# A change to a kernel

A Trainium2 kernel in Tile for eight cores. Each change is traced through the code before it is run; then its result is given, and at the end why.

## The inputs

From the reference program:

~~~python
D_MODEL = 1024
BATCH = 1
SEQ = 1024
DEPTH = 1
CTX_LEN = 256
GRID_W = 64
EPS = 1e-6
N_MOD = 9
D_FF = 2816
DN_HEADS = 4
DN_DK = 128
DN_DV = 128
DN_WIDTH = DN_HEADS * DN_DV
DN_CONV = 5
DN_CHUNK = 64
AT_HEADS = 4
AT_KV_HEADS = 2
AT_GROUP = AT_HEADS // AT_KV_HEADS
AT_HD = 128
AT_WIDTH = AT_HEADS * AT_HD
ATT_SCALE = AT_HD ** -0.5
Q_BLOCK = 128
ROPE_AXIS_DIM = AT_HD // 2
ROPE_THETA = 10000.0
D_MIX = DN_WIDTH + AT_WIDTH
LEN_DN_QKV = 3 * DN_WIDTH
LEN_DN_Z = DN_WIDTH
LEN_DN_B = 2 * DN_HEADS
LEN_DN_A = 2 * DN_HEADS
LEN_AT_Q = AT_WIDTH
LEN_AT_K = AT_KV_HEADS * AT_HD
LEN_AT_V = AT_KV_HEADS * AT_HD
OFF_DN_QKV = 0
OFF_DN_Z = OFF_DN_QKV + LEN_DN_QKV
OFF_DN_B = OFF_DN_Z + LEN_DN_Z
OFF_DN_A = OFF_DN_B + LEN_DN_B
OFF_AT_Q = OFF_DN_A + LEN_DN_A
OFF_AT_K = OFF_AT_Q + LEN_AT_Q
OFF_AT_V = OFF_AT_K + LEN_AT_K
P_IN = OFF_AT_V + LEN_AT_V
kernel_name = "hybrid_deltanet_gqa_macaron_prefix_block"
~~~

The reference program's inputs, by name, type and shape, before any split over the cores:

~~~text
x: bfloat16 [1, 1024, 1024]
c: bfloat16 [1, 1024]
ctx: bfloat16 [1, 256, 1024]
c_ctx: bfloat16 [1024]
w_mod: bfloat16 [1, 1024, 9216]
b_mod: bfloat16 [1, 9216]
g_ffn1: bfloat16 [1, 1024]
ffn1_w1: bfloat16 [1, 1024, 2816]
ffn1_w3: bfloat16 [1, 1024, 2816]
ffn1_w2: bfloat16 [1, 2816, 1024]
g_mix: bfloat16 [1, 1024]
w_in: bfloat16 [1, 1024, 3088]
dn_conv: bfloat16 [1, 5, 1536]
dn_a_log: bfloat16 [1, 2, 4]
dn_dt_bias: bfloat16 [1, 2, 4]
dn_norm: bfloat16 [1, 128]
q_norm: bfloat16 [1, 128]
k_norm: bfloat16 [1, 128]
w_out: bfloat16 [1, 1024, 1024]
g_ffn2: bfloat16 [1, 1024]
ffn2_w1: bfloat16 [1, 1024, 2816]
ffn2_w3: bfloat16 [1, 1024, 2816]
ffn2_w2: bfloat16 [1, 2816, 1024]
g_final: bfloat16 [1024]
~~~

## The kernel

This version passes the check below. Parts that the changes do not touch are left out, as marked.

~~~python
import contextlib
import numpy as np
import ml_dtypes
from concourse import bass, mybir
from concourse.kernels.custom_comms import mesh
from concourse.replica_groups import get_hbm_peer
A = mybir.AluOpType
AF = mybir.ActivationFunctionType
BF = mybir.dt.bfloat16
F32 = mybir.dt.float32
G = [list(range(8))]
EPS = 1e-6
X = mybir.AxisListType.X
T = 168
NRING = 12
def input_shard_spec():
    return {}
def _tables():
    bf = ml_dtypes.bfloat16
    ident = np.eye(128, dtype=np.float32)
    rot = np.zeros((128, 128), np.float32)
    for i in range(64):
# ... lines 23 to 36 left out
    ang = np.concatenate([(tok // 64)[:, None] * freqs, (tok % 64)[:, None] * freqs], 1)
    ang = np.repeat(ang.astype(np.float32), 2, axis=1).T
    cs = np.zeros((8, 128, 2, 164), np.float32)
    sel = np.zeros((8, 16, 2), np.float32)
# ... lines 41 to 54 left out
def kernel(tc, ins, outs):
    nc = tc.nc
    V, S, P, GP = nc.vector, nc.scalar, nc.tensor, nc.gpsimd
# ... lines 58 to 61 left out
    EXPSET, SILUSET = "natural_log_exp_and_others", "silu_and_others"
    S.preload_act_table_set(EXPSET)
    pid = nc.partition_id()
    dirv = pid >> 2
    prv = (pid + 7) % 8
    nxt = (pid + 1) % 8
    hf = pid % 2
    par = nc.s_assert_within(pid + 1 - hf * 2, 0, 7, skip_runtime_bounds_check_because="pairs of even and odd cores")
    pprv = (par + 7) % 8
    pnxt = (par + 1) % 8
    es = contextlib.ExitStack()
    with es:
# ... lines 74 to 79 left out
        def st(shape, dt, name, tag=None):
            return sb.tile(shape, dt, name=name, tag=tag or name)
        def bank(dt=F32):
            n = 512 if dt == F32 else 1024
            return ps.tile([128, n], dt, tag="b", name="bank")
        def mm(out, lhsT, rhs, start=True, stop=True):
            P.matmul(out, lhsT=lhsT, rhs=rhs, start=start, stop=stop)
# ... lines 87 to 95 left out
        wmA = wr.tile([128, 8, 256], BF, tag="w", name="wmA")
        nc.sync.dma_start(out=vc[0:8, :], in_=ins["c"][0].rearrange("(k p) -> k p", p=128))
        nc.sync.dma_start(out=vc[8:16, :], in_=ins["c_ctx"][:].rearrange("(k p) -> k p", p=128))
        nc.sync.dma_start(out=const[:], in_=const_d[:, :])
        GP.dma_start(out=va[0:72, :], in_=ins["b_mod"][0].rearrange("(k p) -> k p", p=128))
        GP.dma_start(out=va[72:80, :], in_=ins["g_ffn1"][0].rearrange("(k p) -> k p", p=128))
        nc.sync.dma_start(out=xa[:, 0, :], in_=x0[bass.ds(pid * 128, 128), :])
        for (o, a, b_, c_) in ((0, pid, prv, nxt), (40, par, pprv, pnxt)):
            q = GP if o else nc.sync
            q.dma_start(out=xb[o:o + 2, :], in_=x0[bass.ds(b_ * 128 + 126, 2), :])
            q.dma_start(out=xb[o + 2:o + 4, :], in_=x0[bass.ds(c_ * 128, 2), :])
            q.dma_start(out=xb[o + 4:o + 6, :], in_=ctx0[bass.ds(b_ * 32 + 30, 2), :])
            q.dma_start(out=xb[o + 6:o + 38, :], in_=ctx0[bass.ds(a * 32, 32), :])
            q.dma_start(out=xb[o + 38:o + 40, :], in_=ctx0[bass.ds(c_ * 32, 2), :])
            if o == 0:
                nc.sync.dma_start(out=xa[:, 1, :], in_=x0[bass.ds(par * 128, 128), :])
                nc.sync.dma_start(out=wmA[:], in_=wmod[:, :, bass.ds(pid * 256, 256)])
        GP.dma_start(out=va[80:88, :], in_=ins["g_mix"][0].rearrange("(k p) -> k p", p=128))
        GP.dma_start(out=va[88:96, :], in_=ins["g_ffn2"][0].rearrange("(k p) -> k p", p=128))
        ones = st([128, 128], BF, "ones")
        onesD = st([128, 128], BF, "onesD")
# ... lines 117 to 127 left out
        def wait_held(i):
            if held[0] is not None:
                tc.add_manual_dep(i.ins, held[0].ins.name, mybir.DependencyInfo(
                    mybir.DependencyClass.Sync, mybir.DependencyReason.DATA), reason="behind the exchange")
        def load_cols(w, c0, n=256):
            t = wr.tile([128, 8, 256], BF, tag="w", name="w")
            wait_held(nc.sync.dma_start(out=t[:, :, 0:n], in_=w.rearrange("(k p) c -> p k c", p=128)[:, :, bass.ds(c0, n)]))
            return t
        def load_rows(w, r0, a=2):
            t = wr.tile([128, 2, 1024], BF, tag="w", name="wrow")
            wait_held(nc.sync.dma_start(out=t[:, 0:a, :], in_=w[bass.ds(r0, 128 * a), :].rearrange("(a p) c -> p a c", p=128)))
            return t
        w1, w3 = [], []
        for i in range(6):
# ... lines 142 to 144 left out
            if i == 1:
# ... lines 146 to 150 left out
                gfrow = st([128, 1024], BF, "gfrow")
                hp = st([128, 2], BF, "hp")
                al_f = ins["dn_a_log"][0].flatten()
                dt_f = ins["dn_dt_bias"][0].flatten()
                for o, i_ in ((vb[0:60, :], ins["dn_conv"][0].rearrange("t (k p) -> (t k) p", p=128)),
                              (vb[60:61, :], ins["dn_norm"][:, :]),
                              (vb[61:62, :], ins["q_norm"][:, :]),
                              (vb[62:63, :], ins["k_norm"][:, :]),
                              (dirc[:], dirs_d[bass.ds(pid, 1)].rearrange("a p f -> p (a f)")),
                              (cst[:], cs_d[bass.ds(pid, 1)].rearrange("a p f -> p (a f)")),
                              (dnrow[:], ins["dn_norm"][0].partition_broadcast(128)),
                              (gfrow[:], ins["g_final"][:].partition_broadcast(128)),
                              (hp[:, 0:1], al_f[bass.ds(pid, 1)].partition_broadcast(128)),
                              (hp[:, 1:2], dt_f[bass.ds(pid, 1)].partition_broadcast(128))):
                    nc.sync.dma_start(out=o, in_=i_)
            if i == 2:
                wmB = [load_cols(ins["w_mod"][0], pid * 896 + 2048 + a * 256, 256 if a < 3 else 128) for a in range(4)]
        cum, mneg, smask = dirc[:, 0:128], dirc[:, 128:256], dirc[:, 256:384]
        vaT = st([128, 96], F32, "vaT")
# ... lines 170 to 175 left out
        ce = st([128, 16], F32, "ce")
        S.activation(out=ce[:], in_=vcT[:], func=AF.Exp, scale=-1.0)
        V.tensor_scalar(out=ce[:], in0=ce[:], scalar1=1.0, scalar2=None, op0=A.add)
        V.reciprocal(ce[:], ce[:])
        V.tensor_tensor(out=ce[:], in0=vcT[:], in1=ce[:], op=A.mult)
# ... lines 181 to 183 left out
        V.tensor_tensor(out=sT[:, :, 1, :], in0=cev, in1=sT[:, :, 0, :], op=A.subtract)
# ... lines 185 to 193 left out
        for kh in range(2):
            for o in range(2):
                (S.copy if o else V.tensor_copy)(xT[:, kh * 4:kh * 4 + 4, o, 2:130],
                                                 bo[o][:, kh * 512:kh * 512 + 512].rearrange("p (k t) -> p k t", k=4))
        bhv = bh[:, 0:640].rearrange("p (k o t) -> p k o t", k=8, o=2)
        V.tensor_copy(xT[:, :, :, 0:2], bhv[:, :, :, 0:2])
        for o in range(2):
            (S.copy if o else V.tensor_copy)(xT[:, :, o, 130:168], bhv[:, :, o, 2:40])
        modT = st([128, 72, 2], F32, "modT")
        def matvec(pm, dst, n, w):
            for i in range(n):
                for k in range(8):
                    mm(pm[:, 4 * i:4 * i + 4], w[i // 2][:, k, (i % 2) * 128:(i % 2) * 128 + 128],
                       sT[:, k].rearrange("p h v -> p (h v)"), k == 0, k == 7)
            pv_ = pm[:, 0:4 * n].rearrange("p (i h v) -> p i h v", h=2, v=2)
            V.tensor_copy(dst, pv_[:, :, 0, :])
            V.tensor_tensor(out=dst, in0=dst, in1=pv_[:, :, 1, :], op=A.add)
# ... lines 211 to 214 left out
        def rstd_of(pn, n, rs):
            S.activation(out=rs, in_=pn[:, 0:n], func=AF.Ln, bias=epst[:])
            S.activation(out=rs, in_=rs, func=AF.Exp, scale=-0.5)
        def mod_coef(gofs, sh, sc, name):
            s1 = st([128, 8, 2], F32, name)
            V.scalar_tensor_tensor(out=s1[:], in0=modT[:, 8 * sc:8 * sc + 8, :], scalar=1.0,
                                   in1=vaT[:, gofs:gofs + 8].unsqueeze(2).to_broadcast([128, 8, 2]),
                                   op0=A.add, op1=A.mult)
            return s1, modT[:, 8 * sh:8 * sh + 8, :]
        def affine(i, dst, src, s1, b1):
            if i:
                S.activation(out=dst, in_=src, func=AF.Identity, scale=s1, bias=b1)
            else:
                V.tensor_scalar(out=dst, in0=src, scalar1=s1, scalar2=b1, op0=A.mult, op1=A.add)
        SEGS = [(0, 132, 0), (132, 168, 1)]
# ... lines 230 to 246 left out
        for k in range(8):
            (V if k < 5 else GP).tensor_tensor(out=xn1f[:, k, :], in0=xTf[:, k, :], in1=rs1[:], op=A.mult)
        V.tensor_tensor(out=modT[:, 0:16, :], in0=mA[:].rearrange("p r (i v) -> p (r i) v", v=2),
                        in1=bT[:, 0:16].unsqueeze(2).to_broadcast([128, 16, 2]), op=A.add)
# ... lines 251 to 265 left out
        for f in range(11):
# ... lines 267 to 271 left out
            sg = wk.tile([128, 512], BF, tag="sg", name="sg")
            S.activation(out=sg[:, 0:TT2], in_=pg[:, 0:TT2], func=AF.Silu)
            V.tensor_tensor(out=gT[:, f].rearrange("p o t -> p (o t)"), in0=pu[:, 0:TT2], in1=sg[:, 0:TT2], op=A.mult)
            for i in range(6 * f - 6, 6 * f):
                if i < 0:
                    continue
                if i % 2:
                    S.mul(diag[:, i, :], ident, vbT[:, i:i + 1])
                else:
                    tc.keep_in_program_order(V.tensor_scalar(out=diag[:, i, :], in0=ident, scalar1=vbT[:, i:i + 1], scalar2=None, op0=A.mult))
# ... lines 282 to 291 left out
        V.tensor_tensor(out=modT[:, 16:72, :], in0=mB[:].rearrange("p r (i v) -> p (r i) v", v=2),
                        in1=bT[:, 16:72].unsqueeze(2).to_broadcast([128, 56, 2]), op=A.add)
        hg2 = st([128, 8, 2], F32, "hg2")
        V.tensor_scalar(out=hg2[:], in0=modT[:, 16:24, :], scalar1=0.5, scalar2=None, op0=A.mult)
# ... lines 296 to 299 left out
        wba = sb.tile([128, 8, 16], BF, name="wba", tag="wba")
# ... lines 301 to 304 left out
        GRP = [(0, 3), (3, 6), (6, 8)]
        def down(o, d0, d1):
            py = bank()
            for dt in range(d0, d1):
                for f in range(11):
                    mm(py[:, (dt - d0) * T:(dt - d0 + 1) * T], w2[f // 2][:, f % 2, dt * 128:(dt + 1) * 128],
                       gT[:, f, o, :], f == 0, f == 10)
            return py
        for (d0, d1) in GRP:
            py = down(1, d0, d1)
            for dt in range(d0, d1):
                for (a, b, v) in SEGS:
                    src = py[:, (dt - d0) * T + a:(dt - d0) * T + b]
                    if v:
                        S.mul(ysnd[:, dt, a:b], src, hg2[:, dt, v:v + 1])
                    else:
                        V.tensor_scalar(out=ysnd[:, dt, a:b], in0=src, scalar1=hg2[:, dt, v:v + 1], scalar2=None, op0=A.mult)
        with tc.collective(replica_groups=G, shared_outs=[yrec[:]], sems=1, alternate_barrier_sems=True) as cc:
            (sm,) = cc.sems
            for arm in tc.SwitchCoreId([mybir.EngineType.Pool], n=128):
                pi = get_hbm_peer(arm.pa)
                cc.remote_dma(yrec[:], ysnd[:], remote_sem=sm, pid=pi.peer_pid,
                              routing_id=pi.peer_routing_id, dma_engine_mask=pi.peer_dma_mask)
            cc.wait_inc(sm, 16, acquire=[yrec[:]])
# ... lines 329 to 331 left out
        for (d0, d1) in GRP:
            GP.tensor_tensor(out=x1T[:, d0:d1, :], in0=xT[:, d0:d1, 0, :], in1=yrec[:, d0:d1, :], op=A.add)
        pn2 = None
        done = 0
# ... lines 336 to 351 left out
        for k in range(8):
            (V if k < 5 else GP).tensor_tensor(out=xn2[:, k, :], in0=x1T[:, k, :], in1=rs2[:], op=A.mult)
        for k in range(8):
            for (a, b, v) in SEGS:
# ... lines 356 to 363 left out
        def dn_proj(g3):
            pp = bank()
            for j in range(3):
                t = g3 * 3 + j
                for k in range(8):
                    mm(pp[:, j * T:(j + 1) * T], wq[t // 2][:, k, (t % 2) * 128:(t % 2) * 128 + 128], h2[:, k, :], k == 0, k == 7)
            V.tensor_copy(pT[:, g3 * 3:g3 * 3 + 3, :].rearrange("p a b -> p (a b)"), pp[:, 0:3 * T])
            for (a, b, m) in ((0, 2, 0), (130, 134, 2), (166, 168, 6)):
                V.tensor_tensor(out=pT[:, g3 * 3:g3 * 3 + 3, a:b], in0=pT[:, g3 * 3:g3 * 3 + 3, a:b],
                                in1=hm[:, m:m + b - a].unsqueeze(1).to_broadcast([128, 3, b - a]), op=A.mult)
        def dn_conv(g3):
            pc = bank()
            for j in range(3):
                t = g3 * 3 + j
                for tap in range(5):
                    mm(pc[:, j * 164:(j + 1) * 164], diag[:, tap * 12 + t, :], pT[:, t, tap:tap + 164], tap == 0, tap == 4)
            S.activation(out=qc[:, g3 * 3:g3 * 3 + 3, :].rearrange("p a b -> p (a b)"), in_=pc[:, 0:492], func=AF.Silu)
# ... lines 381 to 392 left out
        bas = st([128, 32], F32, "bas")
        GP.memset(bas[:], 0.0)
        V.tensor_copy(bas[:, 0:16], pb[:, 0:16])
        V.tensor_copy(bas[0:32, 16:32], pb[0:32, 16:32])
# ... lines 397 to 404 left out
        def l2_sum(i):
            sq = wk.tile([128, 328], BF, tag="asq", name="lsq")
            src = qc[:, 2 * i:2 * i + 2, :].rearrange("p a b -> p (a b)")
            V.tensor_tensor(out=sq[:], in0=src, in1=src, op=A.mult)
            pl = bank()
            mm(pl[:, 0:328], ones[:], sq[:])
            return pl
        def l2_fin(i, pl):
            rn = wk.tile([128, 2, 164], F32, tag="oq", name="lrn")
            rnf = rn[:].rearrange("p a b -> p (a b)")
            S.activation(out=rnf, in_=pl[:, 0:328], func=AF.Ln, bias=epst[:])
            if i < 2:
                S.activation(out=rnf, in_=rnf, func=AF.Exp, scale=-0.5, bias=qbt[:])
            else:
                S.activation(out=rnf, in_=rnf, func=AF.Exp, scale=-0.5)
            w, h0 = i // 2, (i % 2) * 2
            V.tensor_tensor(out=snd[:, 0, h0:h0 + 2, w, 0:128], in0=qc[:, 2 * i:2 * i + 2, 0:128], in1=rn[:, :, 0:128], op=A.mult)
            V.tensor_tensor(out=snd[:, 0, h0:h0 + 2, w, 128:160], in0=qc[:, 2 * i:2 * i + 2, 132:164], in1=rn[:, :, 132:164], op=A.mult)
            V.tensor_copy(snd[:, 1, h0:h0 + 2, w, :], snd[:, 0, h0:h0 + 2, w, :])
        kvs = st([128, 580], BF, "kvs")
        vcs = st([32, 260], BF, "vcs")
        V.memset(kvs[:], 1.0)
        V.memset(vcs[:], 1.0)
        def qk_rope(pp, nt, n, rotm, cost, outf):
            w = nt * n
            raw = wk.tile([128, 512], BF, tag="raw", name="raw")
            S.copy(raw[:, 0:w], pp[:, 0:w])
            yield
            sq = wk.tile([128, 512], BF, tag="asq", name="asq")
            V.tensor_tensor(out=sq[:, 0:w], in0=raw[:, 0:w], in1=raw[:, 0:w], op=A.mult)
            pl = bank()
            mm(pl[:, 0:w], onesH[:], sq[:, 0:w])
            rb = st([128, 3, 512], F32, "rb", "X")
            rn, t1, t2 = rb[:, 0, :], rb[:, 1, :], rb[:, 2, :]
            S.activation(out=rn[:, 0:w], in_=pl[:, 0:w], func=AF.Ln, bias=epst[:])
            S.activation(out=rn[:, 0:w], in_=rn[:, 0:w], func=AF.Exp, scale=-0.5)
            qn = wk.tile([128, 512], BF, tag="aqn", name="aqn")
            V.tensor_tensor(out=qn[:, 0:w], in0=raw[:, 0:w], in1=rn[:, 0:w], op=A.mult)
            pr = bank()
            mm(pr[:, 0:w], rotm, qn[:, 0:w])
            v3 = lambda ap: ap[:, 0:w].rearrange("p (a b) -> p a b", a=nt)
            V.tensor_tensor(out=v3(t1), in0=v3(qn), in1=cost.unsqueeze(1).to_broadcast([128, nt, n]), op=A.mult)
            V.tensor_tensor(out=v3(t2), in0=v3(pr), in1=cs[:, 1, 0:n].unsqueeze(1).to_broadcast([128, nt, n]), op=A.mult)
            outf(v3(t1), v3(t2))
        def k_out(a, b):
            kv = kvs[:, 0:320].rearrange("p (a b) -> p a b", a=2)
            V.tensor_tensor(out=kv[:, :, 0:128], in0=a[:, :, 0:128], in1=b[:, :, 0:128], op=A.add)
            held[0] = V.tensor_tensor(out=kv[:, :, 128:160], in0=a[:, :, 132:164], in1=b[:, :, 132:164], op=A.add)
        wsb = st([128, 40, 128], BF, "wsb", "F")
        UW = wsb[:, 0:20, :].rearrange("p (s c) t -> p s c t", c=2)
        SS, DG = wsb[:, 20:30, :], wsb[:, 30:40, :]
        E2 = st([128, 10, 2, 128], BF, "E2", "G")
        why = "slot order is a permutation"
        def lat_r(s):
            return nc.s_assert_within(dirv * 7 + (s - 2) * (1 - 2 * dirv), 0, 7, skip_runtime_bounds_check_because=why)
        def ctx_r(s):
            return nc.s_assert_within(dirv * 4 + s * 4 * (1 - 2 * dirv), 0, 4, skip_runtime_bounds_check_because=why)
        ab = st([128, 10, 2], F32, "ab")
        nega = st([128, 1], F32, "nega")
        dtb = st([128, 1], F32, "dtb")
        xs = st([128, 2, 10], F32, "xs")
        xab = st([128, 2, 10], F32, "xab")
        sp = st([128, 2, 10], F32, "sp")
        gv = st([128, 10], F32, "gv")
        ghl = st([128, 2, 10], BF, "ghl")
        beta = st([128, 10], F32, "beta")
        ngc = st([128, 10], F32, "ngc")
        gdl = st([128, 10], F32, "gdl")
        eg = st([128, 10], F32, "eg")
        etl = st([128, 10], F32, "etl")
        egl = st([128, 10], F32, "egl")
        SM = st([128, 10, 128], BF, "SM", "hT")
        def gates():
            blat = bar[:, :, 0:16].rearrange("p r (c j) -> p r c j", c=2)
            bctx = bar[0:32, :, 16:32].rearrange("p r (c j) -> p r c j", c=2)
            for s in range(10):
                if s < 2:
                    for q in range(4):
                        r = nc.s_assert_within(dirv * 4 + s * 4 * (1 - 2 * dirv) + q, 0, 7, skip_runtime_bounds_check_because=why)
                        GP.tensor_copy(ab[32 * q:32 * q + 32, s:s + 1, :], bctx[:, bass.ds(r, 1), :, bass.ds(pid, 1)].rearrange("p r c j -> p r (c j)"))
                else:
                    V.tensor_copy(ab[:, s:s + 1, :], blat[:, bass.ds(lat_r(s), 1), :, bass.ds(pid, 1)].rearrange("p r c j -> p r (c j)"))
            yield
            S.activation(out=nega[:], in_=hp[:, 0:1], func=AF.Exp)
            V.tensor_copy(dtb[:], hp[:, 1:2])
            pgv = ab[:].rearrange("p s c -> p c s")
            V.tensor_scalar(out=xs[:, 0, :], in0=pgv[:, 1, :], scalar1=dtb[:], scalar2=None, op0=A.add)
            V.tensor_scalar(out=xs[:, 1, :], in0=pgv[:, 0, :], scalar1=-1.0, scalar2=None, op0=A.mult)
            S.activation(out=xab[:], in_=xs[:], func=AF.Abs)
            S.activation(out=xab[:], in_=xab[:], func=AF.Exp, scale=-1.0)
            S.activation(out=xab[:], in_=xab[:], func=AF.Ln, bias=onet[:])
            V.scalar_tensor_tensor(out=sp[:], in0=xs[:], scalar=0.0, in1=xab[:], op0=A.max, op1=A.add)
            yield
            V.tensor_scalar(out=gv[:], in0=sp[:, 0, :], scalar1=nega[:], scalar2=-1.0, op0=A.mult, op1=A.mult)
            V.tensor_copy(ghl[:, 0, :], gv[:])
            V.tensor_tensor(out=ghl[:, 1, :], in0=gv[:], in1=ghl[:, 0, :], op=A.subtract)
            S.activation(out=beta[:], in_=sp[:, 1, :], func=AF.Exp, scale=-1.0)
            yield
            hpg = tc.high_priority()
            hpg.__enter__()
            pgc = bank()
            for j in range(2):
                mm(pgc[:, 0:10], cum, ghl[:, j, :], j == 0, j == 1)
            for j in range(2):
                mm(pgc[:, 16:26], ones[:], ghl[:, j, :], j == 0, j == 1)
            hpg.__exit__(None, None, None)
            V.tensor_scalar(out=ngc[:], in0=pgc[:, 0:10], scalar1=-1.0, scalar2=None, op0=A.mult)
            V.tensor_tensor(out=gdl[:], in0=pgc[:, 16:26], in1=ngc[:], op=A.add)
            S.activation(out=eg[:], in_=pgc[:, 0:10], func=AF.Exp)
            S.activation(out=etl[:], in_=gdl[:], func=AF.Exp)
            S.activation(out=egl[:], in_=pgc[:, 16:26], func=AF.Exp)
            yield
            for s in range(10):
                V.tensor_scalar(out=SM[:, s, :], in0=smask, scalar1=beta[:, s:s + 1], scalar2=None, op0=A.mult)
            yield
        def dn_pre(s0, n):
            hpg = tc.high_priority()
            hpg.__enter__()
            pe = bank()
            mm(pe[:, 0:n * 128], ident, mneg.unsqueeze(1).to_broadcast([128, n, 128]), True, False)
            for i in range(n):
                for j in range(2):
                    mm(pe[:, i * 128:(i + 1) * 128], ghl[:, j, s0 + i:s0 + i + 1].to_broadcast([128, 128]), cum, False, i == n - 1 and j == 1)
            hpg.__exit__(None, None, None)
            for i in range(n):
                S.activation(out=E2[:, s0 + i, 0, :], in_=pe[:, i * 128:(i + 1) * 128], func=AF.Exp, bias=ngc[:, s0 + i:s0 + i + 1])
            V.tensor_tensor(out=E2[:, s0:s0 + n, 1, :], in0=E2[:, s0:s0 + n, 0, :], in1=SM[:, s0:s0 + n, :], op=A.mult)
        pk = bank()
        for i in range(4):
            pls.append(l2_sum(i))
            if i % 2 == 0:
                j = i // 2
                for k in range(8):
                    mm(pk[:, j * 164:(j + 1) * 164], wak[:, k, j * 128:(j + 1) * 128], h2[:, k, 2:166], k == 0, k == 7)
        next(krope := qk_rope(pk, 2, 164, rotk[:], cosk[:], k_out))
        pv = bank()
        for k in range(8):
            mm(pv[:, 0:256], h2[:, k, 2:130], wav[:, k, :], k == 0, k == 7)
        for k in range(8):
            mm(pv[0:32, 256:512], h2[:, k, 134:166], wav[:, k, :], k == 0, k == 7)
        pq = bank()
        for j in range(4):
            for k in range(8):
                mm(pq[:, j * 128:(j + 1) * 128], waq[j // 2][:, k, (j % 2) * 128:(j % 2) * 128 + 128], h2[:, k, 2:130], k == 0, k == 7)
        pz = bank()
        for i in range(2):
            for k in range(8):
                mm(pz[:, i * 256:(i + 1) * 256], h2[:, k, 2:130], wz[i][:, k, :], k == 0, k == 7)
        for d in range(2):
            (GP.tensor_copy if d else V.tensor_copy)(snd[:, d, :, 2, 0:128], qc[:, 8:12, 0:128])
            (GP.tensor_copy if d else V.tensor_copy)(snd[:, d, :, 2, 128:160], qc[:, 8:12, 132:164])
        gts = gates()
        for i in range(4):
            l2_fin(i, pls[i])
        list(gts)
        for (s0, n) in ((0, 4), (4, 4), (8, 2)):
            dn_pre(s0, n)
        dnr = st([128, 8, 480], BF, "dnr", "D")
        kvr = st([128, 8, 580], BF, "kvr", "B")
        vcr = st([32, 8, 260], BF, "vcr", "O")
        mesh.tile_mesh_alltoall_device(tc, dnr[:], snd[:].rearrange("p d h c t -> p (d h) (c t)"), replica_groups=G)
        zraw = st([128, 512], F32, "zraw", "mixt")
        V.tensor_copy(zraw[:], pz[:])
        aqT = st([128, 4, 128], BF, "aqT")
        big = st([128, 60, 128], BF, "dnbig", "A")
        dns = big[:, 0:30, :].rearrange("p (s c) t -> p s c t", c=3)
        KT, MT = big[:, 30:40, :], big[:, 40:50, :]
        WT = big[:, 50:60, :]
        AN = st([128, 10, 2, 128], BF, "AN")
        XU = st([128, 10, 2, 128], BF, "XU", "xa")
        dv = dnr[:].rearrange("p r (c t) -> p r c t", c=3)
        for s in range(10):
            eng = S.copy if s in (0, 2, 4, 6) else (GP.tensor_copy if s > 7 else V.tensor_copy)
            if s < 2:
                r = ctx_r(s)
                for c in range(1, 3):
                    eng(dns[:, s, c, :].rearrange("p (a t) -> p a t", a=4), dv[:, bass.ds(r, 4), c, 128:160])
            else:
                r = lat_r(s)
                eng(dns[:, s], dv[:, bass.ds(r, 1), :, 0:128].rearrange("p a c t -> p (a c) t"))
        osend = st([128, 8, 128], BF, "osend")
        def sc(t, s0, n, w=128):
            return t[:, s0:s0 + n].unsqueeze(2).to_broadcast([128, n, w])
        def fl(ap):
            return ap.rearrange("p a b -> p (a b)")
        def b3(bk, n, w=128):
            return bk[:, 0:n * w].rearrange("p (a b) -> p a b", a=n)
        def dn_group(s0, n):
            R_ = range(n)
            ptv = bank(BF)
            for i in R_:
                P.transpose(ptv[:, i * 128:(i + 1) * 128], dns[:, s0 + i, 1, :], ident)
            for i in R_:
                P.transpose(ptv[:, 512 + i * 128:640 + i * 128], dns[:, s0 + i, 2, :], ident)
            for i in range(0, n, 2):
                s = s0 + i
                pkq = bank()
                if s >= 2:
                    for q in range(2):
                        mm(pkq[:, q * 256:(q + 1) * 256], dns[:, s + q, 1, :], fl(dns[:, s + q, 0:2, :]))
                    V.tensor_tensor(out=AN[:, s:s + 2].rearrange("p s c t -> p (s c t)"), in0=pkq[:],
                                    in1=E2[:, s:s + 2].rearrange("p s c t -> p (s c t)"), op=A.mult)
                else:
                    for q in range(2):
                        mm(pkq[:, q * 128:(q + 1) * 128], dns[:, s + q, 1, :], dns[:, s + q, 1, :])
                    V.tensor_tensor(out=AN[:, s:s + 2, 1, :], in0=b3(pkq, 2), in1=E2[:, s:s + 2, 1, :], op=A.mult)
            N = AN[:, s0:s0 + n, 1, :]
            ptn = bank(BF)
            for i in R_:
                P.transpose(ptn[:, i * 128:(i + 1) * 128], N[:, i, :], ident)
            Qc = dp.tile([128, n, 128], BF, tag="Q%d" % s0, name="Q")
            S.copy(fl(Qc[:]), ptn[:, 0:n * 128])
            R = dp.tile([128, n, 128], BF, tag="R%d" % s0, name="R")
            V.tensor_tensor(out=R[:], in0=ident.unsqueeze(1).to_broadcast([128, n, 128]), in1=N, op=A.subtract)
            yield
            V.tensor_tensor(out=XU[:, s0:s0 + n, 1, :], in0=ptv[:, 0:n * 128].rearrange("p (a b) -> p a b", a=n), in1=sc(eg, s0, n), op=A.mult)
            S.copy(XU[:, s0:s0 + n, 0, :], ptv[:, 512:512 + n * 128].rearrange("p (a b) -> p a b", a=n))
            V.tensor_tensor(out=KT[:, s0:s0 + n, :], in0=ptv[:, 0:n * 128].rearrange("p (a b) -> p a b", a=n), in1=sc(etl, s0, n), op=A.mult)
            Pc = N
            for lev in range(7):
                pp, pr_, pq_ = None, None, None
                if lev < 5:
                    pp = bank()
                    for i in R_:
                        mm(pp[:, i * 128:(i + 1) * 128], Qc[:, i, :], Pc[:, i, :])
                if lev < 6:
                    pq_ = bank()
                    for i in R_:
                        mm(pq_[:, i * 128:(i + 1) * 128], Pc[:, i, :], Qc[:, i, :])
                if lev > 0:
                    pr_ = bank()
                    for i in R_:
                        mm(pr_[:, i * 128:(i + 1) * 128], Qc[:, i, :], R[:, i, :])
                if pp is not None:
                    Pn = dp.tile([128, n, 128], BF, tag="P%d" % s0, name="P")
                    S.copy(fl(Pn[:]), pp[:, 0:n * 128])
                    Pc = Pn
                if pq_ is not None:
                    Qn = dp.tile([128, n, 128], BF, tag="Q%d" % s0, name="Q")
                    S.copy(fl(Qn[:]), pq_[:, 0:n * 128])
                    Qc = Qn
                if pr_ is not None:
                    Rn = dp.tile([128, n, 128], BF, tag="R%d" % s0, name="R")
                    V.tensor_tensor(out=fl(Rn[:]), in0=pr_[:, 0:n * 128], in1=fl(R[:]), op=A.add)
                    R = Rn
                yield
            for i in range(0, n, 2):
                pu = bank()
                for q in range(2):
                    mm(pu[:, q * 256:(q + 1) * 256], R[:, i + q, :], fl(XU[:, s0 + i + q]))
                if i == 0:
                    V.tensor_tensor(out=UW[:, s0:s0 + 2].rearrange("p s c t -> p s (c t)"), in0=b3(pu, 2, 256), in1=sc(beta, s0, 2, 256), op=A.mult)
                else:
                    for q in range(2):
                        s = s0 + i + q
                        S.mul(fl(UW[:, s]), pu[:, q * 256:(q + 1) * 256], beta[:, s:s + 1])
            yield
            m = n if s0 + n < 10 else n - 1
            for i in range(m):
                V.tensor_scalar(out=DG[:, s0 + i, :], in0=ident, scalar1=egl[:, s0 + i:s0 + i + 1], scalar2=None, op0=A.mult)
            pw = bank()
            for i in range(m):
                mm(pw[:, i * 128:(i + 1) * 128], UW[:, s0 + i, 1, :], KT[:, s0 + i, :])
            V.tensor_tensor(out=MT[:, s0:s0 + m, :], in0=DG[:, s0:s0 + m, :], in1=b3(pw, m), op=A.subtract)
            l0 = max(s0, 2)
            l = s0 + n - l0
            ptw = bank(BF)
            for i in range(l):
                P.transpose(ptw[:, i * 128:(i + 1) * 128], UW[:, l0 + i, 1, :], ident)
            S.copy(fl(WT[:, l0:l0 + l, :]), ptw[:, 0:l * 128])
            yield
        def chain(s0, n):
            for s in range(s0, s0 + n):
                pst = bank()
                mm(pst[:, 0:128], KT[:, s, :], UW[:, s, 0, :], True, s == 0)
                if s > 0:
                    mm(pst[:, 0:128], MT[:, s, :], SS[:, s - 1, :], False, True)
                V.tensor_copy(SS[:, s, :], pst[:, 0:128])
                yield
        def dn_out(s0, n):
            po = bank()
            for i in range(n):
                mm(po[:, i * 128:(i + 1) * 128], WT[:, s0 + i, :], SS[:, s0 + i - 1, :])
            poq = bank()
            for i in range(n):
                mm(poq[:, i * 128:(i + 1) * 128], dns[:, s0 + i, 0, :], SS[:, s0 + i - 1, :])
            vn = wk.tile([128, 4, 128], BF, tag="sg", name="vn")
            V.tensor_tensor(out=vn[:, 0:n, :], in0=UW[:, s0:s0 + n, 0, :], in1=b3(po, n), op=A.subtract)
            oq = wk.tile([128, 4, 128], F32, tag="oq", name="oq")
            for i in range(n):
                S.mul(oq[:, i, :], poq[:, i * 128:(i + 1) * 128], eg[:, s0 + i:s0 + i + 1])
            yield
            po2 = bank()
            for i in range(n):
                mm(po2[:, i * 128:(i + 1) * 128], AN[:, s0 + i, 0, :], vn[:, i, :])
            for i in range(n):
                r = lat_r(s0 + i)
                V.tensor_tensor(out=osend[:, bass.ds(r, 1), :].rearrange("p a b -> p (a b)"), in0=po2[:, i * 128:(i + 1) * 128], in1=oq[:, i, :], op=A.add)
            yield
        def kT(ch, kh):
            if ch < 8:
                return kvr[:, ch, kh * 160:kh * 160 + 128]
            return kvr[:, (ch - 8) * 4:(ch - 8) * 4 + 4, kh * 160 + 128:kh * 160 + 160]
        vcx = st([128, 2, 260], BF, "vcx")
        kc = st([128, 2, 2, 128], BF, "kc")
        mx = st([128, 4, 3], F32, "mx")
        mxx = st([128, 4], F32, "mxx")
        ngm = st([128, 4, 128], BF, "ngm")
        pTt = st([128, 10, 4, 128], BF, "pTt", "X")
        wo = []
        def attn_keys():
            yield from krope
            V.tensor_copy(kvs[:, 320:580].rearrange("p (a b) -> p a b", a=2)[:, :, 0:128], pv[:, 0:256].rearrange("p (a b) -> p a b", a=2))
            V.tensor_copy(vcs[:].rearrange("p (a b) -> p a b", a=2)[:, :, 0:128], pv[0:32, 256:512].rearrange("p (a b) -> p a b", a=2))
            with tc.collective(replica_groups=G, shared_outs=[kvr[:], vcr[:]], sems=1) as cc:
                (sm2,) = cc.sems
                n3 = cc.remote_dma_broadcast_einops(kvr[:], kvs[:], remote_sem=sm2, repeat="R p f -> S p R f")
                n4 = cc.remote_dma_broadcast_einops(vcr[:], vcs[:], remote_sem=sm2, repeat="R p f -> S p R f")
                cc.wait_inc(sm2, n3 + n4, acquire=[kvr[:], vcr[:]])
            wo.extend(load_rows(ins["w_out"][0], i * 256) for i in range(4))
            yield
        def attn_max():
            yield from qk_rope(pq, 4, 128, rotq[:], cosq[:], lambda a, b: V.tensor_tensor(out=aqT[:], in0=a, in1=b, op=A.add))
            yield
            for r in range(8):
                GP.tensor_copy(vcx[(r % 4) * 32:(r % 4) * 32 + 32, r // 4, :], vcr[:, r, :])
            for c in range(2):
                for kh in range(2):
                    GP.tensor_copy(kc[:, c, kh, :].rearrange("p (a b) -> p a b", a=4), kT(8 + c, kh))
            for h in range(4):
                kh = h // 2
                for j in range(3):
                    px = bank()
                    if j < 2:
                        mm(px[:], aqT[:, h, :], kvr[:, 4 * j:4 * j + 4, kh * 160:kh * 160 + 128])
                        V.reduce_max(mx[:, h, j:j + 1], px[:], axis=X)
                    else:
                        mm(px[:, 0:256], aqT[:, h, :], kc[:, :, kh, :])
                        V.reduce_max(mx[:, h, j:j + 1], px[:, 0:256], axis=X)
                    yield
            V.tensor_reduce(mxx[:], mx[:], axis=X, op=A.max)
            for h in range(4):
                V.tensor_scalar(out=ngm[:, h, :], in0=ident, scalar1=mxx[:, h:h + 1], scalar2=-1.0, op0=A.mult, op1=A.mult)
            yield
        def attn_exp():
            for ch in range(10):
                px = bank()
                for kh in range(2):
                    kk = kT(ch, kh) if ch < 8 else kc[:, ch - 8, kh, :]
                    mm(px[:, kh * 256:kh * 256 + 256], kk, fl(aqT[:, 2 * kh:2 * kh + 2, :]), True, False)
                    mm(px[:, kh * 256:kh * 256 + 256], ones[:], fl(ngm[:, 2 * kh:2 * kh + 2, :]), False, True)
                S.activation(out=fl(pTt[:, ch]), in_=px[:], func=AF.Exp, scale=float(128 ** -0.5))
                yield
        def run(*gens):
            gens = list(gens)
            while gens:
                for g in list(gens):
                    try:
                        next(g)
                    except StopIteration:
                        gens.remove(g)
        def seq(*gs):
            for g in gs:
                yield from g
        order.close()
        run(dn_group(0, 4), dn_group(4, 4), dn_group(8, 2), seq(attn_keys(), attn_max()))
        run(seq(chain(0, 5), dn_out(2, 4), chain(5, 4), dn_out(6, 4)), attn_exp())
        orec = st([128, 8, 128], BF, "orec")
        mesh.tile_mesh_alltoall_device(tc, orec[:], osend[:], replica_groups=G)
        S.preload_act_table_set(SILUSET)
        zg = st([128, 4, 128], BF, "zg")
        S.activation(out=fl(zg[:]), in_=zraw[:], func=AF.Silu)
        S.preload_act_table_set(EXPSET)
        V.tensor_tensor(out=zg[:], in0=zg[:], in1=dnrow[:].unsqueeze(1).to_broadcast([128, 4, 128]), op=A.mult)
        mixt = st([128, 8, 128], BF, "mixt", "mixt")
        atr = st([128, 4], F32, "atr")
        for h in range(4):
            kh = h // 2
            po = bank()
            for ch in range(10):
                vv = kvr[:, ch, 320 + kh * 130:320 + kh * 130 + 129] if ch < 8 else vcx[:, ch - 8, kh * 130:kh * 130 + 129]
                mm(po[:, 0:129], pTt[:, ch, h, :], vv, ch == 0, ch == 9)
            V.reciprocal(atr[:, h:h + 1], po[:, 128:129])
            V.tensor_scalar(out=mixt[:, 4 + h, :], in0=po[:, 0:128], scalar1=atr[:, h:h + 1], scalar2=None, op0=A.mult)
        mixT = st([128, 8, 128], BF, "mixT")
        pmt = bank(BF)
        for h in range(4):
            P.transpose(pmt[:, h * 128:(h + 1) * 128], mixt[:, 4 + h, :], ident)
        V.tensor_copy(fl(mixT[:, 4:8, :]), pmt[:, 0:512])
        x2T = st([128, 8, 128], F32, "x2T", "B")
        sq3 = st([128, 8, 128], BF, "sq3", "G")
        order = es.enter_context(contextlib.ExitStack())
        order.enter_context(tc.manual_schedule(engines={mybir.EngineType.DVE, mybir.EngineType.Activation}))
        pps = [bank(), bank()]
        def proj(c0, first):
            for dt in range(8):
                o = (dt % 4) * 128
                for c in range(c0, c0 + 4):
                    mm(pps[dt // 4][:, o:o + 128], wo[c // 2][:, c % 2, dt * 128:(dt + 1) * 128], mixT[:, c, :],
                       first and c == c0 and dt % 4 == 0, not first and c == c0 + 3 and dt % 4 == 3)
        proj(4, True)
        os_ = st([128, 4, 128], F32, "os_", "h2")
        V.tensor_tensor(out=os_[:], in0=orec[:, 0:4, :], in1=orec[:, 4:8, :], op=A.add)
        oss = st([128, 4], F32, "oss")
        ojunk = wk.tile([128, 4, 128], BF, tag="raw", name="ojunk")
        for h in range(4):
            S.activation(out=ojunk[:, h, :], in_=os_[:, h, :], func=AF.Square, accum_out=oss[:, h:h + 1])
        S.activation(out=oss[:], in_=oss[:], func=AF.Ln, scale=1.0 / 128, bias=epst[:])
        S.activation(out=oss[:], in_=oss[:], func=AF.Exp, scale=-0.5)
        for h in range(4):
            V.scalar_tensor_tensor(out=mixt[:, h, :], in0=os_[:, h, :], scalar=oss[:, h:h + 1], in1=zg[:, h, :], op0=A.mult, op1=A.mult)
        pmt2 = bank(BF)
        for h in range(4):
            P.transpose(pmt2[:, h * 128:(h + 1) * 128], mixt[:, h, :], ident)
        V.tensor_copy(fl(mixT[:, 0:4, :]), pmt2[:, 0:512])
        proj(0, False)
# ... lines 821 to 831 left out
        for k in range(8):
            (V if k < 5 else GP).tensor_tensor(out=xn3[:, k, :], in0=x2T[:, k, :], in1=rs3[:], op=A.mult)
        for k in range(8):
            affine(k < 5, h3[:, k, :], xn3[:, k, :], s1c[:, k, 0:1], b1c[:, k, 0:1])
# ... lines 836 to 843 left out
        for j in range(2):
            for i in range(6):
                a = 4 if i < 5 else 2
                t = wr.tile([128, 4, 512], BF, tag="w", name="w2b")
# ... lines 848 to 850 left out
        for f0 in range(0, 22, 4):
# ... lines 852 to 858 left out
            sg = wk.tile([128, 512], BF, tag="sg", name="sg")
            S.activation(out=sg[:, 0:m * 128], in_=pg[:, 0:m * 128], func=AF.Silu)
            V.tensor_tensor(out=fl(g2[:, f0:f0 + m, :]), in0=pu[:, 0:m * 128], in1=sg[:, 0:m * 128], op=A.mult)
            if f0 == 4:
# ... lines 863 to 869 left out
                for j in range(2):
                    pa = bank()
                    pb2 = bank()
                    for i in range(4):
# ... lines 874 to 876 left out
                        mm(pb2[:, i * 128:(i + 1) * 128], ones[:], dg8[:, k, :])
                    S.copy(x2[:, j * 512:(j + 1) * 512], pa[:])
                    V.tensor_copy(g8[:, j * 512:(j + 1) * 512], pb2[:])
        S.preload_act_table_set(EXPSET)
# ... lines 881 to 884 left out
        for j in range(2):
# ... lines 886 to 891 left out
            sj = wk.tile([128, 512], BF, tag="raw", name="sj")
            S.activation(out=sj[:], in_=x3[:, sl], func=AF.Square, accum_out=fss[:, j:j + 1])
            V.tensor_tensor(out=xg3[:, sl], in0=x3[:, sl], in1=gfrow[:, sl], op=A.mult)
        V.tensor_tensor(out=fsum[:], in0=fss[:, 0:1], in1=fss[:, 1:2], op=A.add)
        S.activation(out=fsum[:], in_=fsum[:], func=AF.Ln, scale=1.0 / 1024, bias=epst[:])
        S.activation(out=fsum[:], in_=fsum[:], func=AF.Exp, scale=-0.5)
        yot = st([128, 2, 512], BF, "yot", "mixt")
        yo = [yot[:, 0, :], yot[:, 1, :]]
        yg = [st([128, 8, 512], BF, "yg%d" % j, ("A", "F")[j]) for j in range(2)]
        V.tensor_scalar(out=yo[0], in0=xg3[:, 0:512], scalar1=fsum[:], scalar2=None, op0=A.mult)
        S.mul(yo[1], xg3[:, 512:1024], fsum[:])
        ov = outs[0][0].rearrange("(r p) f -> p r f", p=128)
        with tc.collective(replica_groups=G, shared_outs=[yg[0][:], yg[1][:]], sems=2) as cc:
# ... lines 905 to 912 left out
~~~

## The check

Each version is built for the chip and then run in the instruction-level simulator with its race detector on. The run must end, and the outputs must be finite and agree with the reference within bounds. A version can fail by a data race, a semaphore race, a deadlock, NaN or inf, wrong values, a read of memory that it has not written, or a refusal by the build. The simulator fills memory that was never written with NaN and refuses most reads of bytes that still belong to an earlier tile. Tile gives a tile its slot at its first write; tiles of one tag take their slots in the order in which the code first writes them, while other ready work may be reordered; a deadlock over slots is found when the kernel is built.

## Change 1, to the kernel above

~~~diff
--- before.py
+++ after.py
@@ -474,6 +474,9 @@
         etl = st([128, 10], F32, "etl")
         egl = st([128, 10], F32, "egl")
         SM = st([128, 10, 128], BF, "SM", "hT")
+        S.activation(out=nega[:], in_=hp[:, 0:1], func=AF.Exp)
+        V.tensor_copy(dtb[:], hp[:, 1:2])
+        pgv = ab[:].rearrange("p s c -> p c s")
         def gates():
             blat = bar[:, :, 0:16].rearrange("p r (c j) -> p r c j", c=2)
             bctx = bar[0:32, :, 16:32].rearrange("p r (c j) -> p r c j", c=2)
@@ -483,11 +486,8 @@
                         r = nc.s_assert_within(dirv * 4 + s * 4 * (1 - 2 * dirv) + q, 0, 7, skip_runtime_bounds_check_because=why)
                         GP.tensor_copy(ab[32 * q:32 * q + 32, s:s + 1, :], bctx[:, bass.ds(r, 1), :, bass.ds(pid, 1)].rearrange("p r c j -> p r (c j)"))
                 else:
-                    V.tensor_copy(ab[:, s:s + 1, :], blat[:, bass.ds(lat_r(s), 1), :, bass.ds(pid, 1)].rearrange("p r c j -> p r (c j)"))
-            yield
-            S.activation(out=nega[:], in_=hp[:, 0:1], func=AF.Exp)
-            V.tensor_copy(dtb[:], hp[:, 1:2])
-            pgv = ab[:].rearrange("p s c -> p c s")
+                    GP.tensor_copy(ab[:, s:s + 1, :], blat[:, bass.ds(lat_r(s), 1), :, bass.ds(pid, 1)].rearrange("p r c j -> p r (c j)"))
+            yield
             V.tensor_scalar(out=xs[:, 0, :], in0=pgv[:, 1, :], scalar1=dtb[:], scalar2=None, op0=A.add)
             V.tensor_scalar(out=xs[:, 1, :], in0=pgv[:, 0, :], scalar1=-1.0, scalar2=None, op0=A.mult)
             S.activation(out=xab[:], in_=xs[:], func=AF.Abs)
@@ -556,16 +556,10 @@
         gts = gates()
         for i in range(4):
             l2_fin(i, pls[i])
-        list(gts)
-        for (s0, n) in ((0, 4), (4, 4), (8, 2)):
-            dn_pre(s0, n)
         dnr = st([128, 8, 480], BF, "dnr", "D")
         kvr = st([128, 8, 580], BF, "kvr", "B")
         vcr = st([32, 8, 260], BF, "vcr", "O")
         mesh.tile_mesh_alltoall_device(tc, dnr[:], snd[:].rearrange("p d h c t -> p (d h) (c t)"), replica_groups=G)
-        zraw = st([128, 512], F32, "zraw", "mixt")
-        V.tensor_copy(zraw[:], pz[:])
-        aqT = st([128, 4, 128], BF, "aqT")
         big = st([128, 60, 128], BF, "dnbig", "A")
         dns = big[:, 0:30, :].rearrange("p (s c) t -> p s c t", c=3)
         KT, MT = big[:, 30:40, :], big[:, 40:50, :]
@@ -573,6 +567,9 @@
         AN = st([128, 10, 2, 128], BF, "AN")
         XU = st([128, 10, 2, 128], BF, "XU", "xa")
         dv = dnr[:].rearrange("p r (c t) -> p r c t", c=3)
+        next(gts)
+        next(gts)
+        next(gts)
         for s in range(10):
             eng = S.copy if s in (0, 2, 4, 6) else (GP.tensor_copy if s > 7 else V.tensor_copy)
             if s < 2:
@@ -582,6 +579,12 @@
             else:
                 r = lat_r(s)
                 eng(dns[:, s], dv[:, bass.ds(r, 1), :, 0:128].rearrange("p a c t -> p (a c) t"))
+        list(gts)
+        for (s0, n) in ((0, 4), (4, 4), (8, 2)):
+            dn_pre(s0, n)
+        zraw = st([128, 512], F32, "zraw", "mixt")
+        V.tensor_copy(zraw[:], pz[:])
+        aqT = st([128, 4, 128], BF, "aqT")
         osend = st([128, 8, 128], BF, "osend")
         def sc(t, s0, n, w=128):
             return t[:, s0:s0 + n].unsqueeze(2).to_broadcast([128, n, w])
@@ -619,7 +622,8 @@
             yield
             V.tensor_tensor(out=XU[:, s0:s0 + n, 1, :], in0=ptv[:, 0:n * 128].rearrange("p (a b) -> p a b", a=n), in1=sc(eg, s0, n), op=A.mult)
             S.copy(XU[:, s0:s0 + n, 0, :], ptv[:, 512:512 + n * 128].rearrange("p (a b) -> p a b", a=n))
-            V.tensor_tensor(out=KT[:, s0:s0 + n, :], in0=ptv[:, 0:n * 128].rearrange("p (a b) -> p a b", a=n), in1=sc(etl, s0, n), op=A.mult)
+            for i in R_:
+                S.mul(KT[:, s0 + i, :], ptv[:, i * 128:(i + 1) * 128], etl[:, s0 + i:s0 + i + 1])
             Pc = N
             for lev in range(7):
                 pp, pr_, pq_ = None, None, None
@@ -675,11 +679,14 @@
             yield
         def chain(s0, n):
             for s in range(s0, s0 + n):
+                hpg = tc.high_priority()
+                hpg.__enter__()
                 pst = bank()
                 mm(pst[:, 0:128], KT[:, s, :], UW[:, s, 0, :], True, s == 0)
                 if s > 0:
                     mm(pst[:, 0:128], MT[:, s, :], SS[:, s - 1, :], False, True)
                 V.tensor_copy(SS[:, s, :], pst[:, 0:128])
+                hpg.__exit__(None, None, None)
                 yield
         def dn_out(s0, n):
             po = bank()
@@ -707,7 +714,7 @@
             return kvr[:, (ch - 8) * 4:(ch - 8) * 4 + 4, kh * 160 + 128:kh * 160 + 160]
         vcx = st([128, 2, 260], BF, "vcx")
         kc = st([128, 2, 2, 128], BF, "kc")
-        mx = st([128, 4, 3], F32, "mx")
+        sct = st([128, 4, 1280], BF, "sct", "C")
         mxx = st([128, 4], F32, "mxx")
         ngm = st([128, 4, 128], BF, "ngm")
         pTt = st([128, 10, 4, 128], BF, "pTt", "X")
@@ -737,12 +744,14 @@
                     px = bank()
                     if j < 2:
                         mm(px[:], aqT[:, h, :], kvr[:, 4 * j:4 * j + 4, kh * 160:kh * 160 + 128])
-                        V.reduce_max(mx[:, h, j:j + 1], px[:], axis=X)
+                        S.copy(sct[:, h, 512 * j:512 * j + 512], px[:])
                     else:
                         mm(px[:, 0:256], aqT[:, h, :], kc[:, :, kh, :])
-                        V.reduce_max(mx[:, h, j:j + 1], px[:, 0:256], axis=X)
+                        S.copy(sct[:, h, 1024:1280], px[:, 0:256])
                     yield
-            V.tensor_reduce(mxx[:], mx[:], axis=X, op=A.max)
+                GP.tensor_tensor(out=sct[:, h, 0:640], in0=sct[:, h, 0:640], in1=sct[:, h, 640:1280], op=A.max)
+                GP.tensor_tensor(out=sct[:, h, 0:320], in0=sct[:, h, 0:320], in1=sct[:, h, 320:640], op=A.max)
+                V.reduce_max(mxx[:, h:h + 1], sct[:, h, 0:320], axis=X)
             for h in range(4):
                 V.tensor_scalar(out=ngm[:, h, :], in0=ident, scalar1=mxx[:, h:h + 1], scalar2=-1.0, op0=A.mult, op1=A.mult)
             yield
~~~

### Trace

1. Hunks, in order.
   - (a) `nega`, `dtb` and the view `pgv` move out of `gates()` to just above it.
   - (b) The eight latent copies into `ab` change from `V` to `GP`.
   - (c) `list(gts)` and the three `dn_pre` calls leave their place ahead of `tile_mesh_alltoall_device`, and `zraw` and `aqT` theirs just behind it.
   - (d) Three `next(gts)` are placed before the `dns` copy loop; the rest of `gts`, `dn_pre`, `zraw` and `aqT` follow it.
   - (e) `KT` is filled by `S.mul` per slot instead of one `V.tensor_tensor`.
   - (f) `chain` gets `tc.high_priority()` around each step.
   - (g) `mx` is replaced by `sct`, [128, 4, 1280] bf16 under tag "C".
   - (h) Scores go PSUM to `sct` by `S.copy`, then two `GP` max halvings and one `V.reduce_max` per head.

2. Hunk (a). `nega` reads `hp[:, 0:1]` and `dtb` reads `hp[:, 1:2]`. Both columns are written by DMAs in the `i == 1` branch, far above, under the same tile. `pgv` is only an access pattern on `ab`. Could it be formed before `ab` has an address? `cum, mneg, smask = dirc[...]` are likewise patterns on a symbolic tile; the slot comes at the first write, and the reads through `pgv` come after the ten `ab` writes. Within `gates()`, `pgv`, `nega` and `dtb` resolve as closure names bound before the generator first runs.

3. Hunk (b). For s = 2 the copy takes `blat[:, lat_r(2), :, pid]`, shape [128, 1, 2], to `ab[:, 2:3, :]`; s = 9 fills `ab[:, 9:10, :]`. Slots 0 and 1 are filled in four 32-partition pieces each, so all of `ab` is written. `bar` is indexed by partition slices and received outside PSUM in the passing kernel: Pool already reads `bctx`, a view of the same tile. The Trainium skill's GPSIMD page warns that consecutive Pool instructions are no barrier between its cores. Does a new Pool copy read partitions that the Pool instruction before it wrote on another core? No: all ten copies read `bar` and write disjoint slots of `ab`, and the readers of `ab` are on Vector, behind generated waits. `lat_r` on Pool with a dynamic slice is already used for s = 8 and 9 of `dns`.

4. Hunk (d), generator count. The yields of `gates()` are: after `ab`; after `sp`; after `beta`; after `egl`; after `SM`. Three `next` calls run through `beta`. `list(gts)` then runs `pgc`, `ngc`, `gdl`, `eg`, `etl`, `egl` and `SM`. `dn_pre` needs `ghl` (third part), `ngc` (fourth) and `SM` (fifth); all precede it. `eg`, `etl`, `beta` and `egl` precede `dn_group`. No read of a missing value.

5. PSUM banks. `bank()` tiles come under one tag. The pool's `bufs` is in left-out lines; the hardware has 8 banks. Open at `pz` are four `pls`, `pk`, `pv`, `pq`, `pz`; `pk` ends with the `S.copy` inside `next(krope)`. The four `l2_fin` calls free `pls`. Held then: `pv`, `pq`, `pz`, three. The old order also wrote `pgc` and three `pe` banks while `pz` was held, since `zraw` came after `dn_pre` there too. So the allocation order of banks is unchanged: `pgc`, `pe`, `pe`, `pe`, then `ptv`. No new cycle from banks.

6. Could the new order hang across cores? The `dns` copies on `S` and `V` wait for `dnr`, and `eg`, `E2`, `zraw` now sit behind them if the order is fixed. The exchange needs `snd`, whose writers are `l2_fin` and the `qc` copies, all placed before the collective. `snd` needs nothing from `gates()`. Every core can therefore send before any core waits on a receive. Pool copies of `ab` after the collective need only `bar`, received earlier. No cycle.

7. Slots and the reorder. `big` (tag "A") is now first written before `SM` (tag "hT"), `E2` (tag "G") and `zraw` (tag "mixt"). For a hang, a moved gate read would have to use the tile that `dnr` or `big` replaces. In SBUF, the moved gate and `dn_pre` work reads `bar`, `hp`, `dirc`, `ident`, `ones`, `SM` (tag "hT"), `E2` (tag "G") and small tiles with tags of their own; the tag of `bar` is in a left-out line and is not guessed at. `zraw` still ends at `zg`, before `mixt` takes the tag.

8. Hunk (e). For n = 4, i = 3: `ptv[:, 384:512]` times `etl[:, s0 + 3]` goes to `KT[:, s0 + 3, :]`, [128, 128]. `ptv` columns 0 to 511 are the key transposes, as in the removed line. Scalar may read bf16 from PSUM at an element-aligned address, by the Trainium skill's PSUM page, and the output is SBUF. Scalar and Vector both read the `ptv` bank: a collision? Both already did (`S.copy(XU...)`), and Tile orders same-bank pairs of engines.

9. Hunk (f). Entry and exit both lie before the `yield`, so the priority does not leak into another generator. Data edges stand: `MT[:, s]`, `SS[:, s - 1]`, `KT[:, s]`. Trip s = 0 makes one matmul with start and stop; s = 8 makes two. First writes in one tag keep code order, so priority cannot take a bank out of turn.

10. Hunks (g), (h), coverage. For head 0: j = 0 fills 0:512, j = 1 fills 512:1024, j = 2 fills 1024:1280. First halving: 0:640 with 640:1280; second: 0:320 with 320:640; then the reduction over 320. All 1280 scores enter. The in-place output coincides exactly with `in0` and is disjoint from `in1`, and each Pool core stays on its own partitions. Head 3 is the same, and `mxx[:, 0:4]` is complete before `ngm`. Pool touches only SBUF here.

11. Does bf16 rounding of the maximum alter results? `ngm` was already bf16. The same shift enters the numerator and the `129`th column sum in `po`, so it cancels in `atr`; only a small offset in the exponent remains. No overflow follows from it.

12. Space and tag "C". `sct` takes 4 × 1280 × 2 = 10,240 bytes per partition. The other users of "C" lie in left-out lines, so neither a sum nor the life of the former tile can be formed. On the printed lines nothing reads such a tile after `sct`.

13. Forecast: no printed line yields a fault. The riskiest new access is the first write of `sct` in a shared slot; Tile's release wait on the former tile closes the overlap, with its lifetime unseen. Next is the gate work behind the exchange, closed by `snd` being complete before the collective. A pass is the likelier result.

Verdict before the run: it passes the check (chance of passing: 76 in 100).

### Result

The version was refused by the build.

~~~text
AssertionError: tensor_tensor on nc.gpsimd: max with in0 dt.bfloat16, in1 dt.bfloat16 and out dt.bfloat16 has no Pool-engine datapath: with a floating-point out the Pool engine runs only pow, or add, subtract and mult on floating-point inputs (neuron-cc: NCC_IBIR766 "the Pool engine only supports pow/add/subtract/mult for float TensorTensor", or NCC_IXCG966 / NCC_IXCG083 when in0 is a 32- or 64-bit integer); use nc.vector.tensor_tensor
~~~

## Trying a fix

The message says that a Pool `tensor_tensor` with op max and bfloat16 for in0, in1 and out has no Pool datapath: with a floating-point output Pool runs only pow, add, subtract and mult. Hunk (h) of the change brought in two such lines in `attn_max`: the halvings of `sct[:, h, 0:640]` with `sct[:, h, 640:1280]`, and of `sct[:, h, 0:320]` with `sct[:, h, 320:640]`. `sct` is declared BF, so both lines match the message, and the first is enough to stop the build. The other printed Pool `tensor_tensor` calls use add or mult. A repair can run both max steps on an engine that has the operation. Vector does, as the message itself advises, so the copies to `sct`, the halvings and the short `V.reduce_max` can all stay.

~~~diff
--- before.py
+++ after.py
@@ -750,6 +750,6 @@
                         S.copy(sct[:, h, 1024:1280], px[:, 0:256])
                     yield
-                GP.tensor_tensor(out=sct[:, h, 0:640], in0=sct[:, h, 0:640], in1=sct[:, h, 640:1280], op=A.max)
-                GP.tensor_tensor(out=sct[:, h, 0:320], in0=sct[:, h, 0:320], in1=sct[:, h, 320:640], op=A.max)
+                V.tensor_tensor(out=sct[:, h, 0:640], in0=sct[:, h, 0:640], in1=sct[:, h, 640:1280], op=A.max)
+                V.tensor_tensor(out=sct[:, h, 0:320], in0=sct[:, h, 0:320], in1=sct[:, h, 320:640], op=A.max)
                 V.reduce_max(mxx[:, h:h + 1], sct[:, h, 0:320], axis=X)
             for h in range(4):
~~~

Both max steps now run on Vector, with inputs that start in the same partition and an output that coincides exactly with in0, so no element is overwritten before it is read. No tile or byte is added. The refusal came while the code was being traced, so it may hide a later fault: the 10,240 bytes of `sct` under tag "C", or the gate reads of `bar` now behind the exchange, both of which rest on left-out lines. A pass is likelier than not. Chance of passing: 77 in 100.

The patched version passed the check.

The run confirms that `max` on bf16 passes on Vector, and the patch cures the fault for the check; the patched version was not run on a chip. It adds no order beyond the data edges and Vector's own queue, and keeps `sct` and its copies, but gives up the part of the change that put the halvings on Pool. The space of `sct` and the late gate reads, which the forecast left open on left-out lines, passed with the whole and were not tested alone.

## Why change 1 failed

The deciding rule comes from the message: what an engine may run depends on the operation together with the dtypes, and Pool has no `tensor_tensor` max with a floating-point output. Before the change these lines were protected because the row maximum ran entirely on Vector: `V.reduce_max(mx[:, h, j:j + 1], ...)` and then `V.tensor_reduce(mxx[:], mx[:], axis=X, op=A.max)`.

On a chip. The build refuses this version, so no program exists and nothing reaches a chip.

The trace in hindsight. Step 10 went wrong. It visited the two `GP.tensor_tensor(..., op=A.max)` lines and checked coverage, overlap and "Pool touches only SBUF here", but never asked whether Pool has `max` for bf16. Memory reach was taken as enough for legality. The printed code gave a warning, though not the rule: each earlier printed `GP.tensor_tensor`, such as `out=xn2[:, k, :]` with `A.mult` and `out=x1T[:, d0:d1, :]` with `A.add`, stays within add and mult, so `max` was a new pairing of engine and operation.

Step 13 therefore ranked the first write of `sct` in tag "C" as the riskiest access, when the operation on it was the fault. The patched version keeps that write in that tag, and it passed.

Step 5 holds: the order of bank allocation is unchanged, although `zraw` now frees `pz` after the `dns` copies instead of before them. The patched version passed with that placement.

Steps 2 and 3 miscount the writes of `ab` as ten. The loop makes sixteen copies: four 32-partition pieces for each of slots 0 and 1, and one copy for each of the eight latent slots. The pieces of one slot are disjoint in partitions, not in slots; all sixteen read only `bar`, so the conclusion of step 3 stands.

To carry over. When a change puts a `tensor_tensor` on `GP`, check the operation against the dtypes as well as the memory: by the message, a floating-point output on Pool allows only pow, or add, subtract and mult on floating-point inputs, so a bf16 `max` is refused.
